# A change to a kernel

A Trainium2 kernel in raw Bass. Each change is traced through the code before it is run; then its result is given, and at the end why.

## The inputs

From the reference program:

~~~python
D_MODEL = 1024
BATCH = 1
SEQ = 512
DEPTH = 2
HEAD_DIM = 64
A_HEADS = 8
A_KV_HEADS = 2
B_HEADS = 8
B_KV_HEADS = 2
IDX_HEADS = 8
IDX_DIM = 64
WINDOW = 128
BLOCK = 128
TOPK_MAX = 256
ROPE_THETA = 10000.0
D_FF = ((-(-8 * D_MODEL // 3)) + 255) // 256 * 256
ALPHA = (2.0 * DEPTH) ** 0.25
BETA = (8.0 * DEPTH) ** -0.25
A_Q = A_HEADS * HEAD_DIM
A_KV = A_KV_HEADS * HEAD_DIM
B_Q = B_HEADS * HEAD_DIM
B_KV = B_KV_HEADS * HEAD_DIM
I_Q = IDX_HEADS * IDX_DIM
I_K = IDX_DIM
I_W = IDX_HEADS
_PIECES = [A_Q, A_KV, A_KV, B_Q, B_KV, B_KV, I_Q, I_K]
SPLITS = [int(v) for v in np.cumsum(_PIECES)]
D_IN = SPLITS[-1] + I_W
kernel_name = "hybrid_swa_sink_dsa_deepnorm_adaln"
_drawn_inputs = setup_inputs
def setup_inputs(seed: int = 0) -> dict:
    key = jax.random.key(seed)
    ks = jax.random.split(key, 20)
    f32 = jnp.float32
    nrm = lambda k, shape, s: jax.random.normal(k, shape, f32) * s
    x = nrm(ks[0], (BATCH, SEQ, D_MODEL), 1.0)
    c = nrm(ks[1], (BATCH, D_MODEL), 1.0)
    offset = jax.random.randint(ks[2], (BATCH, 1), 0, 1024, dtype=jnp.int32)
    positions = offset + jnp.arange(SEQ, dtype=jnp.int32)[None, :]
    w_ada = nrm(ks[3], (DEPTH, D_MODEL, 6 * D_MODEL), 0.5 * D_MODEL ** -0.5)
    b_ada = nrm(ks[4], (DEPTH, 6 * D_MODEL), 0.01)
    col_scale = np.ones((D_IN,), np.float32)
    col_scale[SPLITS[1]:SPLITS[2]] = BETA
    col_scale[SPLITS[4]:SPLITS[5]] = BETA
    w_in = nrm(ks[5], (DEPTH, D_MODEL, D_IN), D_MODEL ** -0.5) * jnp.asarray(col_scale)
    attn_sinks = nrm(ks[6], (DEPTH, A_HEADS), 1.0)
    g_a = 1.0 + nrm(ks[7], (DEPTH, A_Q), 0.02)
    g_b = 1.0 + nrm(ks[8], (DEPTH, B_Q), 0.02)
    w_o = nrm(ks[9], (DEPTH, A_Q + B_Q, D_MODEL), BETA * (A_Q + B_Q) ** -0.5)
    ln1_g = 1.0 + nrm(ks[10], (DEPTH, D_MODEL), 0.02)
    ln1_b = nrm(ks[11], (DEPTH, D_MODEL), 0.02)
    w_gate = nrm(ks[12], (DEPTH, D_MODEL, D_FF), D_MODEL ** -0.5)
    w_up = nrm(ks[13], (DEPTH, D_MODEL, D_FF), D_MODEL ** -0.5)
    w_down = nrm(ks[14], (DEPTH, D_FF, D_MODEL), BETA * D_FF ** -0.5)
    ln2_g = 1.0 + nrm(ks[15], (DEPTH, D_MODEL), 0.02)
    ln2_b = nrm(ks[16], (DEPTH, D_MODEL), 0.02)
    return {"x": x, "c": c, "positions": positions, "w_ada": w_ada, "b_ada": b_ada,
            "w_in": w_in, "attn_sinks": attn_sinks, "g_a": g_a, "g_b": g_b, "w_o": w_o,
            "ln1_g": ln1_g, "ln1_b": ln1_b, "w_gate": w_gate, "w_up": w_up, "w_down": w_down,
            "ln2_g": ln2_g, "ln2_b": ln2_b}
def setup_inputs(seed=0):
    import zlib
    import numpy as np
    out = dict(_drawn_inputs(seed))
    spreads = {}
    factors = {'attn_sinks': 4.013, 'g_a': 6.032, 'g_b': 5.72}
    for name, (base, spread) in spreads.items():
        noise = np.random.default_rng([zlib.crc32(name.encode()), seed]).standard_normal(out[name].shape)
        drawn = base * np.exp(spread * noise) if base else spread * noise
        out[name] = __import__('jax').numpy.asarray(drawn.astype(out[name].dtype))
    for name, factor in factors.items():
        out[name] = (out[name] * factor).astype(out[name].dtype)
    return out
~~~

## The kernel

This version passes the check below. Parts that the changes do not touch are left out, as marked.

~~~python
from contextlib import ExitStack
import numpy as np
import concourse.bass as bass
from concourse import mybir
F32 = mybir.dt.float32
F32R = mybir.dt.float32r
I32 = mybir.dt.int32
ALU = mybir.AluOpType
ACT = mybir.ActivationFunctionType
P = 128
D_MODEL, SEQ, DEPTH = 1024, 512, 2
HD = 64
HEADS = 8
KV_HEADS = 2
PAIRS = HEADS // KV_HEADS
TOPK = min(256, SEQ // 4)
D_FF = ((-(-8 * D_MODEL // 3)) + 255) // 256 * 256
ALPHA = (2.0 * DEPTH) ** 0.25
LN_EPS, RMS_EPS = 1e-5, 1e-6
ROPE_THETA = 10000.0
T = SEQ // P
KD = D_MODEL // P
HALF = D_MODEL // 2
FC = D_FF // P
FG = (12, FC - 12)
PW = 1024
CW = (512, 328, 512, 256, 512)
CK = (2, 2, 2, 4, 2)
CP = tuple(KD // k for k in CK)
C0P = tuple(sum(CP[:c]) for c in range(5))
WO_P = sum(CP)
GU_P = (WO_P + 8, WO_P + 8 + 2 * FG[0] + FG[0])
DN_P = (GU_P[0] + 2 * FG[0], GU_P[1] + 2 * FG[1])
NP = DN_P[1] + FG[1]
RING = 4
assert NP % RING == 0 and NP == 92 and D_MODEL == 1024 and SEQ == 512
PHASES = [(C0P[c], CP[c]) for c in range(5)] + [(WO_P, 4), (WO_P + 4, 4)]
for _g in range(2):
    PHASES += [(DN_P[_g], FG[_g] // 2), (DN_P[_g] + FG[_g] // 2, FG[_g] // 2)]
# ... lines 40 to 46 stand in the diff
A_BANK, C_BANK, E_BANK, GU_TEMP = (0, 1), 2, (4, 3), (6, 7)
def own_units():
    units = [("G1", 0), ("X", 0)]
    for f in range(SEVEN_F):
        units += [("S4", f - 1)] if f > 0 else []
        units += [("X", f + 1)] if f + 1 < SEVEN_F else []
    return units + [("S4", SEVEN_F - 1)]
OWN_UNITS = own_units()
SUMS = ("S2", "S4")
UNITS = [("A", t) for t in range(T)] + [("B", 0), ("B", 1), ("B", 3), ("B", 2)]
IDX_TILES = (3, 2, 1)
WO0_ORDER = (0, 3, 1, 2)
SC_AT = (None, 0, 256, 640)
SC_W = 1152
P_RING = 4
QB_BANK = 5
QB_FREE = 40
REDUCE_AT = 36
PAIRS_FROM = 48
PT_RING = 4
DVE_HEADS = (3, 7)
LAG_T, LAG_V = 3, 5
LAG_NORM, LAG_ROOT, LAG_SCALE, LAG_Y, LAG_SPLIT = 6, 7, 8, 11, 12
QB_FRONT = 3
QB_STEPS = (None,) * QB_FRONT + (1,) + tuple(4 + 5 * n // 2 for n in range((T - 1) * CP[4]))
ROPE_AT = tuple(QB_STEPS[CP[4] * t + CP[4] - 1] + 2 for t in range(T))
QB_AT = (9, 21, 30, 45)
ASIDE = range(2 * KD + 4, 3 * KD)
WO_AT = (42, 47, 52, 57)
GATE_AT = 63
GAIN_AT = (39, 44, 49, 54, 58, 60, 62, 64)
AFFINE_AT = (4, 8, 18, 28)
EARLY_ROUNDS = 2
INDEX_ROUNDS = 3
ROUNDS_AT = {1: [5 * n // 2 for n in range(TOPK // 8 - EARLY_ROUNDS)],
             2: [8, 12, 16, 19, 24, 26, 29] + [39, 41, 43, 46, 48, 50, 52],
             3: [1 + 13 * n // 4 for n in range(TOPK // 8 - EARLY_ROUNDS - INDEX_ROUNDS)]}
ROUND_TILES = {i: [t for t in IDX_TILES if i in ROUNDS_AT[t]] for i in range(64)}
MASKS_AT = {36: (1,), 41: (3,), 54: (2,)}
SH1, SC1, SH2, SC2, GT1, GT2 = range(6)
ADA_ORDER = ((0, SH1), (0, SC1), (0, SH2), (0, GT1), (0, SC2), (1, SH1), (1, SC1), (1, SH2), (1, SC2),
             (0, GT2), (1, GT1), (1, GT2))
ADA_COLUMNS = 8
SUM_FIRST = ((1, 3, 5, 7), (8, 9, 10))
VECTOR_FIRST = ((0, 2, 4, 6), (11, 12, 13, 14, 15))
MOD_WIDE = (P, 64)
TAKEN = -3.3e38
CUT = -3.1e38
NEG = -1.0e38
def keys_of(unit):
    kind, t = unit
    lo = max(t - 1, 0) * P if kind == "A" else 0
    return lo, (t + 1) * P
def build_trunk(nc, x, c_col, positions, inv_freq, weights, w_ada, b_ada, b_gate, ln_col, ln_row, sinks, g_col, out):
    with ExitStack() as ctx:
        def sb(name, shape, dt=F32, on=ctx):
            return on.enter_context(nc.sbuf_tensor(name, shape, dt))
        def sem(name):
            return ctx.enter_context(nc.semaphore(name))
        bank = [ctx.enter_context(nc.psum_tensor(f"bank{i}", [P, 512], F32)) for i in range(8)]
        w_raw = sb("w_raw", [P, RING, PW])
        w_hi = sb("w_hi", [P, RING, PW], F32R)
        w_lo = sb("w_lo", [P, RING, PW], F32R)
        xs = sb("xs", [P, T, D_MODEL])
        with ExitStack() as behind:
# ... lines 112 to 278 left out
        t_hi_ready = sem("t_hi_ready")
        t_lo_ready = sem("t_lo_ready")
# ... lines 281 to 357 left out
        def seven(l, g):
            return g == 1 and l in SEVEN
        def lap7(l):
            return SEVEN.index(l)
        def at_f(l, f):
            return lap7(l) * SEVEN_F + f + 1
        def at_p3(l, f):
            return lap7(l) * (SEVEN_F - 1) + f + 1
        def at_own(l, kind, f):
            return lap7(l) * len(OWN_UNITS) + OWN_UNITS.index((kind, f)) + 1
        def at_sum(l, kind, f):
            return lap7(l) * 2 * SEVEN_F + 2 * f + SUMS.index(kind) + 1
# ... lines 370 to 455 left out
        def _(pool):
# ... lines 457 to 522 left out
            def input_sums(l):
# ... lines 524 to 536 left out
                pool.wait_ge(t_raw, 4 * lap7(l) + 2)
# ... lines 538 to 583 left out
            for l in range(DEPTH):
# ... lines 585 to 640 left out
                if l == 0:
                    base = 5 * KD + RING
                    turns = FG[0] // 2 - int(0 in SEVEN)
# ... lines 644 to 649 left out
                    if l not in SEVEN:
                        ada_fetch(6 * DEPTH * KD)
                if l in SEVEN:
# ... lines 653 to 664 left out
        def _(pe):
# ... lines 666 to 1032 left out
                    elif i < 64 and i % 2 == 0:
                        pair_scores(l, i // 8, i % 8)
                    if 0 <= i - LAG_T < 64:
                        transpose_p(l, (i - LAG_T) // 8, (i - LAG_T) % 8)
                    if i in QB_STEPS:
                        project_qb(l, QB_STEPS.index(i) // CP[4], QB_STEPS.index(i) % CP[4])
                    if 0 <= i - LAG_V < 64:
                        head_values(l, (i - LAG_V) // 8, (i - LAG_V) % 8)
                    if i == 64 + LAG_V:
                        pe.wait_ge(masked, at_head(l, 7, 7))
                        spread_gate(l, 0, 4)
                    if i - 64 - LAG_V in (0, 1):
                        out_first(l, WO0_ORDER[i - 64 - LAG_V])
                    if i in QB_AT:
                        transpose_q(l, 4, QB_AT.index(i), in_bank2)
                        in_bank2 = ("qb", QB_AT.index(i))
                    if (i - LAG_Y) % 8 == 7 and i > LAG_Y:
                        transpose_y(l, (i - LAG_Y) // 8, in_bank2)
                        in_bank2 = ("y", (i - LAG_Y) // 8)
            def gate_up_seven(l):
                parts = {"G1": (hT_hi, hT_lo, b11), "G2": (hT_hi, hT_lo, b21), "S4": (hT_hi, hT_lo, b22),
                         "S3": (hT_hi, hT_lo, b12)}
                rows = {"S1": (t1_hi, t1_lo), "S2": (t2_hi, t2_lo), "U2": (t4_hi, t4_lo)}
                def product(dst, kind, f, first, last):
                    if kind in rows:
                        m_hi, m_lo = rows[kind]
                    else:
                        hi, lo, block = parts[kind]
                        m_hi, m_lo = hi[(slice(None),) + block], lo[(slice(None),) + block]
                    hi, lo = unit_in(w_hi, kind, f), unit_in(w_lo, kind, f)
                    if kind in ("S2", "G2"):
                        pe.wait_ge(hi_ready, converted(l, gate_piece(f)))
                    elif kind == "U2" or (kind == "G1" and f > 0):
                        pe.wait_ge(hi_ready, converted(l, up_piece(f - (kind == "G1"))))
                    else:
                        pe.wait_ge(unit_hi, at_own(l, "X" if kind in ("S1", "S3") else kind, f))
                    for k in range(KD // 2):
                        w = hi[:, k * P:(k + 1) * P]
                        pe.matmul(dst, w, m_hi[:, k, :], start=first and k == 0, stop=False,
                                  skip_group_check=not first)
                        pe.matmul(dst, w, m_lo[:, k, :], start=False, stop=False, skip_group_check=not first)
                    if kind in ("S2", "G2"):
                        pe.wait_ge(lo_ready, converted(l, gate_piece(f)))
                    elif kind == "U2" or (kind == "G1" and f > 0):
                        pe.wait_ge(lo_ready, converted(l, up_piece(f - (kind == "G1"))))
                    else:
                        pe.wait_ge(unit_lo, at_own(l, "X" if kind in ("S1", "S3") else kind, f))
                    for k in range(KD // 2):
                        m = pe.matmul(dst, lo[:, k * P:(k + 1) * P], m_hi[:, k, :], start=False,
                                      stop=last and k == KD // 2 - 1, skip_group_check=not first)
                    return m
                def a_sum(f):
                    return bank[A_BANK[f % 2]][:, 0:COLS]
                c_sum = bank[C_BANK][:, 0:COLS]
                def e_sum(f):
                    return bank[E_BANK[f % 2]][:, 0:COLS]
                def p1(f):
                    if f >= 2:
                        pe.wait_ge(gu1_ready, at_f(l, f - 2))
                    product(a_sum(f), "G1", f, True, True).then_inc(p1_done, 1)
                def p6(f):
                    if f == 0:
                        pe.wait_ge(t_lo_ready, 4 * lap7(l) + 2)
                    pe.wait_ge(c_seeded, at_f(l, f))
                    product(a_sum(f), "S2", f, False, True).then_inc(p6_done, 1)
                def p7(f):
                    if f == 0:
                        pe.wait_ge(t_lo_ready, 4 * lap7(l) + 4)
                    pe.wait_ge(p16_taken, at_f(l, f))
                    product(a_sum(f), "S3", f, False, True).then_inc(p7_done, 1)
                def p4(f):
                    pe.wait_ge(p167_taken, at_f(l, f))
                    product(a_sum(f), "U2", f, False, True).then_inc(p4_done, 1)
                def p2(f):
                    pe.wait_ge(c_seeded, at_f(l, f))
                    product(c_sum, "G2", f, False, True).then_inc(p2_done, 1)
                def p5(f):
                    if f == 0:
                        pe.wait_ge(t_lo_ready, 4 * lap7(l) + 1)
                        pe.wait_ge(z_done, at_z(l, DN01, 0))
                    if f >= 2:
                        pe.wait_ge(gate2_summed, at_f(l, f - 2))
                    product(e_sum(f), "S1", f, True, True).then_inc(p5_done, 1)
                def p3(f):
                    pe.wait_ge(up2_summed, at_f(l, f))
                    m = product(e_sum(f), "S4", f, False, True)
                    if f < SEVEN_F - 1:
                        m.then_inc(p3_done, 1)
                    else:
                        m.then_inc(piece_used, 3)
                pe.wait_ge(z_done, at_z(l, DN00, T - 1))
                for part in (p1, p5, p6, p2, p7):
                    part(0)
                for f in range(1, SEVEN_F):
                    p1(f)
                    p4(f - 1)
                    p6(f)
                    if f == SEVEN_F - 1:
                        pe.wait_ge(p4_done, at_f(l, f - 1))
                        nc.tensor.sem_inc(piece_used, 2 * SEVEN_F - 3)
                    p2(f)
                    p7(f)
                    p5(f)
                    p3(f - 1)
                p4(SEVEN_F - 1)
                p3(SEVEN_F - 1)
            def gate_up(l, g):
                s0 = slot(l, GU_P[g])
                b0 = GU_BANK[g]
                def first_product(j, half):
                    cols = slice(half * 256, (half + 1) * 256)
                    dst = bank[b0 + j][:, cols]
                    s = (s0 + j) % RING
                    def product_of(w_part, h_part, first=False, last=False):
                        for k in range(KD):
                            m = pe.matmul(dst, w_part[:, s, k * P:(k + 1) * P], h_part[:, k, cols],
                                          start=first and k == 0, stop=last and k == KD - 1)
                        return m
                    if half == 0:
                        pe.wait_ge(gate_read if j % 2 == 0 else gu_ready, gu_before(l, g) + j // 2 + 1)
                        pe.wait_ge(z_done, at_z(l, WO1, j))
                        pe.wait_ge(hi_ready, converted(l, GU_P[g] + j))
                    if j == 0:
                        pe.wait_ge(h_hi, at_tile(2 * l + 1, 2 * half + 1))
                    product_of(w_hi, hT_hi, first=True)
                    if j == 0:
                        pe.wait_ge(lo_ready, converted(l, GU_P[g]))
                        product_of(w_lo, hT_hi)
                        pe.wait_ge(h_lo, at_tile(2 * l + 1, 2 * half + 1))
                        return product_of(w_hi, hT_lo, last=True)
                    product_of(w_hi, hT_lo)
                    pe.wait_ge(lo_ready, converted(l, GU_P[g] + j))
                    return product_of(w_lo, hT_hi, last=True)
                def wait_turn(j, i):
                    pe.wait_ge(hi_ready, i * 4 + converted(l, GU_P[g] + j))
                    pe.wait_ge(lo_ready, i * 4 + converted(l, GU_P[g] + j))
                    pe.wait_ge(gate_read if j % 2 == 0 else gu_ready, i * 2 + (gu_before(l, g) + j // 2 + 1))
                def product(j, cols):
# ... lines 1171 to 1200 left out
            def down(l, g, half):
# ... lines 1202 to 1206 left out
                def wait_tile(t):
# ... lines 1208 to 1217 left out
                    elif q == DN10:
                        pe.wait_ge(z_done, at_z(l, DN01, t))
                        if l in SEVEN and t == 0:
                            pe.wait_ge(gate2_summed, at_f(l, SEVEN_F - 2))
                        elif l in SEVEN and t >= 2:
# ... lines 1223 to 1302 left out
        def _(act):
# ... lines 1304 to 1454 left out
            def split_input(l, n):
                hi, raw = ((t1_hi[:], t1_b), (t2_hi[:], t2_b), (t4_hi[:], t4_b),
                           (hT_hi[(slice(None),) + b12], hT_lo_raw[(slice(None),) + b12]))[n]
                act.wait_ge(t_raw, 4 * lap7(l) + (2, 2, 3, 4)[n])
                if n == 1:
                    act.wait_ge(gt_spread, 2 * l + 2)
                elif n == 2 and l == 0:
                    act.wait_ge(ada_used, ring_place(6 * DEPTH * KD - KD))
                nc.scalar.activation(hi, raw, ACT.Copy).then_inc(t_hi_ready, 1)
# ... lines 1464 to 1576 left out
            for dst, src in ((modb[:], b_ada), (lnc[:], ln_col), (gcol[:], g_col)):
                act.dma_start(dst, src).then_inc(small_in, 16)
            act.dma_start(nsink[:], sinks.to_broadcast([P, DEPTH, HEADS])).then_inc(small_in, 16)
            act.wait_ge(c_in, 16)
            nc.scalar.activation(cc[:, 1, :], cc[:, 0, :], ACT.Silu).then_inc(rope_table, 1)
            nc.scalar.sem_inc(gate_read, 2)
            act.wait_ge(rope_table, 1)
            for n in SUM_FIRST[0] + SUM_FIRST[1]:
                act.wait_ge(ada_first_in[n], 16)
                nc.scalar.activation(first_ada[n], first_ada[n], ACT.Copy, scale=cc[:, 1, n % KD:n % KD + 1])\
                    .then_inc(ada_scaled, 1)
            act.wait_ge(rope_angle, 1)
            nc.scalar.activation(angles[:, 1, 0:256], bank[5][:, 0:2 * P], ACT.Sin).then_inc(rope_table, 1)
            convert(0, 1)
            build_h(0, 0, 4, 0)
            convert(0, 2)
            for t in range(1, T):
                build_h(0, t, 4, (None, 3, 4, 4)[t])
            for l in range(DEPTH):
                for c in range(2):
                    if c == 1 and l == 0:
                        for n in range(4):
                            convert(l, C0P[1] + 2 + n)
                            scale_aside(n)
                    if c == 1:
                        convert(l, C0P[2] + 2)
                    for t in range(T):
                        if (l, c) != (0, 0):
                            evacuate(l, c, t)
                        if c == 0 and t == 1:
                            convert(l, C0P[1] + 2)
                    if (l, c) != (0, 0):
                        convert(l, C0P[c + 1] + 3 + c)
                for t in range(T):
                    copy_q(l, 0, t)
                convert(l, C0P[3] + 1)
                copy_keys(l, 1)
                for n in range(6):
                    for h in range(4):
                        relu(l, n // 2, 4 * (n % 2) + h)
                    if n == 0:
                        convert(l, C0P[3] + 2)
                    elif n <= T:
                        evacuate(l, 2, n - 1)
                convert(l, C0P[4] + 3)
                for t in range(T):
                    evacuate(l, 3, t)
                for t in range(T):
                    copy_q(l, 2, t)
                convert(l, C0P[4] + 4)
                nc.scalar.activation(exp_first[:], ident[:, 0:1], ACT.Exp)
                copy_keys(l, 3)
                attention(l)
                for t in range(T):
                    convert(l, WO_P + 4 + t + 1)
                for t in range(2):
                    build_h(2 * l + 1, t, 0, 0)
                convert(l, GU_P[0] + 3)
                for t in range(2, T):
                    build_h(2 * l + 1, t, 0, GU_P[0] + 4)
                feed(l, 0)
                act.wait_ge(h_lo, at_tile(2 * l + 1, T - 1))
                act.wait_ge(h_hi, at_tile(2 * l + 1, T - 1))
                act.dma_start(scratch[:], b_gate[2 * l + 1].to_broadcast([P, D_MODEL])).then_inc(gate_in[1], 16)
                if l in SEVEN:
                    for n, upto in enumerate((DN_P[0] + 8, DN_P[0] + 9, DN_P[0] + 10, DN_P[0] + 11)):
                        convert(l, upto)
                        split_input(l, n)
                    convert(l, GU_P[1])
                    feed_seven(l)
                else:
                    convert(l, GU_P[1] + 4)
                    feed(l, 1)
                convert(l, NP)
                if l + 1 < DEPTH:
                    for t in range(2):
                        build_h(2 * l + 2, t, 4, 0)
                    convert(l + 1, 3)
                    for t in range(2, T):
                        build_h(2 * l + 2, t, 4, 4)
            n = rs_index(DEPTH - 1, 12 + T - 1)
            nc.scalar.activation(exp_first[:], ident[:, 0:1], ACT.Sqrt)
            act.wait_ge(rs_asked, n + 1)
            nc.scalar.activation(rs_out[:, n:n + 1], rs_in[:, n:n + 1], ACT.Sqrt).then_inc(last_root, 1)
        @block.vector
        def _(dve):
            steps = [0]
            top_step = {t: 0 for t in IDX_TILES}
            conv = [0]
            def step(ins):
                steps[0] += 1
                ins.then_inc(dve_step, 1)
                dve.wait_ge(dve_step, steps[0])
            def convert(l, upto):
                while conv[0] < min(l * NP + upto, DEPTH * NP):
                    p = conv[0]
                    dve.wait_ge(hi_ready, p + 1)
                    if WO_P + 4 <= p % NP < WO_P + 8:
                        dve.wait_ge(weight_gained, 8 * l + p % NP - WO_P + 1)
                        dve.wait_ge(lo_ready, p)
                    nc.vector.tensor_tensor(w_lo[:, p % RING, :], w_raw[:, p % RING, :],
                                            w_hi[:, p % RING, :].bitcast(F32), ALU.subtract).then_inc(lo_ready, 1)
                    conv[0] += 1
            def ada_group(g, k0=0, k1=KD):
                for k in range(k0, k1):
                    n = g * KD + k
                    if k > 0:
                        dve.wait_ge(ada_used, ring_place(n))
                    ada_piece(n, k, g)
            def first_vector(g):
                for i, n in enumerate(VECTOR_FIRST[g]):
                    if (g, i) == (0, 1):
                        dve.wait_ge(pos_in, 16 * 2)
                        rope_tables()
                    dve.wait_ge(ada_first_in[n], 16)
                    for half in range(2):
                        cols = slice(half * HALF, (half + 1) * HALF)
                        done = 8 * g + 2 * i + half
                        out = ada_acc[:, g, cols] if n == VECTOR_FIRST[g][-1] else bank[half][:]
                        c = cc[:, 1, n % KD:n % KD + 1]
                        if i == 0:
                            if g > 0:
                                dve.wait_ge(ada_half, 8)
                            m = nc.vector.tensor_scalar(out, first_ada[n][:, cols], c, None, ALU.mult)
                        else:
                            dve.wait_ge(ada_half, done - 1)
                            m = nc.vector.scalar_tensor_tensor(out=out, in0=first_ada[n][:, cols], scalar=c,
                                                               in1=bank[half][:], op0=ALU.mult, op1=ALU.add)
                        m.then_inc(ada_half, 1)
            def ada_piece(n, k, g):
                dve.wait_ge(ada_in[n % RING], 16 * ring_lap(n))
                acc = ada_acc[:, acc_of(g), :]
                if k == 0:
                    if g == 11:
                        dve.wait_ge(gt_spread, 2)
# ... lines 1712 to 1994 left out
            def attention(l):
                for i in range(64 + LAG_SPLIT):
# ... lines 1997 to 2011 left out
                        if on_dve(u, h):
                            copy_p(l, u, h)
                    for lag, part in ((LAG_NORM, norm_y), (LAG_ROOT, ask_root), (LAG_SPLIT, split_y)):
                        if (i - lag) % 8 == 7 and i > lag:
                            part(l, (i - lag) // 8)
                    if i == 64 + LAG_ROOT:
                        take_gate(l, 0, 4)
                        if l == 0:
                            ada_group(4, 0, 4)
                        residual(l, WO0, WO0_ORDER[0], True)
                        if l == 0:
                            ada_group(4, 4, 7)
                conv[0] += 4
            def feed(l, g):
                p0 = GU_P[g]
                f0 = gu_before(l, g)
                s0 = slot(l, p0)
                with_ada = (l, g) == (0, 0)
                def low_half(i, j):
                    s = (s0 + j) % RING
                    dve.wait_ge(hi_ready, i * 4 + converted(l, p0 + j))
                    nc.vector.tensor_tensor(w_lo[:, s, :], w_raw[:, s, :], w_hi[:, s, :].bitcast(F32),
                                            ALU.subtract).then_inc(lo_ready, 1)
                def ada_pieces(i, acc, k0, k1):
                    for k in range(k0, k1):
                        n = 4 * KD + k
                        dve.wait_ge(ada_in[n % RING], i * (16 * KD // RING) + 16 * ring_lap(n))
                        if k == 0:
                            m = nc.vector.tensor_scalar(acc, ada_w[:, n % RING, :], cc[:, 1, 0:1], None, ALU.mult)
                        else:
                            dve.wait_ge(ada_used, i * KD + ring_place(n))
                            m = nc.vector.scalar_tensor_tensor(out=acc, in0=ada_w[:, n % RING, :],
                                                               scalar=cc[:, 1, k:k + 1], in1=acc,
                                                               op0=ALU.mult, op1=ALU.add)
                        m.then_inc(ada_used, 1)
                for i0, i1 in ((0, 1), (1, 5), (5, 6)) if with_ada else ((0, FG[g] // 2),):
                    with dve.Fori(i0, i1) as i:
                        for f in range(2):
                            if with_ada and i0 > 0:
                                ada_pieces(i, ada_acc[:, acc_of(4 + i0), :], 4 * f, 4 * f + 4)
                            low_half(i, 2 * f + 4)
                            dve.wait_ge(piece_used, i * 4 + used(l, p0 + 2 * f + 1))
                            dve.wait_ge(gate_read, i * 2 + (f0 + f + 1 + 2))
                            nc.vector.tensor_tensor(gu[:, f, :], bank[GU_BANK[g] + 2 * f + 1][:], silu_g[:, f, :],
                                                    ALU.mult).then_inc(gu_ready, 1)
                            low_half(i, 2 * f + 5)
                            dve.wait_ge(gu_hi_ready, i * 2 + (f0 + f + 1))
                            at = bass.ds(i * 2 + f, 1)
                            nc.vector.tensor_tensor(gu_lo[:, at, :], gu[:, f:f + 1, :],
                                                    gu_hi[:, at, :].bitcast(F32), ALU.subtract)\
                                .then_inc(gu_lo_ready, 1)
                            dve.wait_ge(gu_lo_ready, i * 2 + (f0 + f + 1))
                        if with_ada and i1 == 5:
                            dve.wait_ge(mod_reduced, i + 4)
                            for half in range(2):
                                nc.vector.tensor_reduce(mod_sum[:, 4 * half:4 * half + 4],
                                                        bank[2 + half][:].rearrange("p (k s) -> p k s", k=4),
                                                        mybir.AxisListType.X, ALU.add).then_inc(mod_summed, 1)
                            dve.wait_ge(mod_summed, i * 2)
                            nc.vector.tensor_tensor(mod[:, bass.ds(i + 4, 1), :], mod_sum[:].unsqueeze(1),
                                                    modb[:, bass.ds(i + 4, 1), :], ALU.add).then_inc(mod_taken, 1)
                if with_ada:
                    dve.wait_ge(mod_taken, ADA_COLUMNS)
                conv[0] += 4 * (FG[g] // 2)
            def split_input(l, n):
                hi, lo, raw = ((t1_hi[:], t1_lo[:], t1_b), (t2_hi[:], t2_lo[:], t2_b), (t4_hi[:], t4_lo[:], t4_b),
                               tuple(x[(slice(None),) + b12] for x in (hT_hi, hT_lo, hT_lo_raw)))[n]
                dve.wait_ge(t_raw, 4 * lap7(l) + (2, 3, 3, 4)[n])
                dve.wait_ge(t_hi_ready, 4 * lap7(l) + n + 1)
                nc.vector.tensor_tensor(lo, raw, hi.bitcast(F32), ALU.subtract).then_inc(t_lo_ready, 1)
            def sum_weights(l, f):
                gate, up = w_raw[:, slot(l, gate_piece(f)), :], w_raw[:, slot(l, up_piece(f)), :]
                raw_ready(dve, l, up_piece(f))
                raw_ready(dve, l, gate_piece(f))
                nc.vector.tensor_tensor(x_row[:, HALF:PW], up[:, 0:HALF], up[:, HALF:PW], ALU.add).then_inc(x_summed, 1)
                nc.vector.tensor_tensor(x_row[:, 0:HALF], gate[:, 0:HALF], up[:, 0:HALF], ALU.subtract)\
                    .then_inc(x_summed, 1)
            def low_first(l):
                dve.wait_ge(unit_hi, at_own(l, "G1", 0))
                nc.vector.tensor_tensor(unit_in(w_lo, "G1", 0), w_raw[:, slot(l, gate_piece(0)), 0:HALF],
                                        unit_in(w_hi, "G1", 0).bitcast(F32), ALU.subtract).then_inc(unit_lo, 1)
            def low_y(l, f):
                dve.wait_ge(hi_ready, converted(l, up_piece(f - 1)))
                src, dst = y_views(l, f, w_lo)
                nc.vector.tensor_tensor(dst, src, y_views(l, f, w_hi)[1].bitcast(F32), ALU.subtract)\
                    .then_inc(lo_ready, 1)
            def low_z(l, f):
                dve.wait_ge(hi_ready, converted(l, gate_piece(f)))
                dve.wait_ge(weights_summed, at_sum(l, "S4", f))
                nc.vector.tensor_tensor(both_in(w_lo, "S2", f), w_raw[:, slot(l, gate_piece(f)), :],
                                        both_in(w_hi, "S2", f).bitcast(F32), ALU.subtract).then_inc(lo_ready, 1)
            def low_x(l, f):
                dve.wait_ge(unit_hi, at_own(l, "X", f))
                nc.vector.tensor_tensor(both_in(w_lo, "S1", f), x_row, both_in(w_hi, "S1", f).bitcast(F32),
                                        ALU.subtract).then_inc(unit_lo, 1)
                dve.wait_ge(unit_lo, at_own(l, "X", f))
            def low_s4(l, f):
                dve.wait_ge(unit_hi, at_own(l, "S4", f))
                nc.vector.tensor_tensor(unit_in(w_lo, "S4", f), s4_row[f % 2], unit_in(w_hi, "S4", f).bitcast(F32),
                                        ALU.subtract).then_inc(unit_lo, 1)
            def low_last_u2(l):
                f = SEVEN_F - 1
                dve.wait_ge(hi_ready, converted(l, up_piece(f)))
                nc.vector.tensor_tensor(unit_in(w_lo, "U2", f), w_raw[:, slot(l, up_piece(f)), HALF:PW],
                                        unit_in(w_hi, "U2", f).bitcast(F32), ALU.subtract).then_inc(lo_ready, 1)
            def feed_seven(l):
                def gu_temp(f):
                    return bank[GU_TEMP[f % 2]]
                def sum_gate2(f):
                    if f < SEVEN_F - 1:
                        dve.wait_ge(p3_done, at_p3(l, f))
                    else:
                        dve.wait_ge(piece_used, used(l, DN_P[1] - 1))
                    dve.wait_ge(p16_taken, at_f(l, f))
                    nc.vector.tensor_tensor(silu_out[:, COLS:SEQ], bank[E_BANK[f % 2]][:, 0:COLS], p16_copy[f % 2],
                                            ALU.add).then_inc(gate2_summed, 1)
                def sum_up2(f):
                    dve.wait_ge(p5_done, at_f(l, f))
                    dve.wait_ge(p167_taken, at_f(l, f))
                    nc.vector.tensor_tensor(gu_temp(f)[:, COLS:SEQ], bank[E_BANK[f % 2]][:, 0:COLS], p167_copy,
                                            ALU.add).then_inc(up2_summed, 1)
                def multiply_first(f):
                    dve.wait_ge(p4_done, at_f(l, f))
                    dve.wait_ge(silu1_done, at_f(l, f))
                    nc.vector.tensor_tensor(gu_temp(f)[:, 0:COLS], bank[A_BANK[f % 2]][:, 0:COLS],
                                            silu_out[:, 0:COLS], ALU.mult).then_inc(gu1_ready, 1)
                def multiply_second(f):
                    dve.wait_ge(gate_read, gu_before(l, 1) + f + 1 + 2)
                    dve.wait_ge(up2_summed, at_f(l, f))
                    nc.vector.tensor_tensor(gu_temp(f)[:, COLS:SEQ], gu_temp(f)[:, COLS:SEQ], silu_out[:, COLS:SEQ],
                                            ALU.mult).then_inc(gu_ready, 1)
                def low_half(f):
                    dve.wait_ge(gu_hi_ready, gu_before(l, 1) + f + 1)
                    nc.vector.tensor_tensor(gu_lo[:, f, :], gu_temp(f)[:], gu_hi[:, f, :].bitcast(F32), ALU.subtract)\
                        .then_inc(gu_lo_ready, 1)
                    dve.wait_ge(gu_lo_ready, gu_before(l, 1) + f + 1)
                sum_weights(l, 1)
# ... lines 2149 to 2202 left out
            for l in range(DEPTH):
                convert(l, 4)
                if l == 0:
                    for t in range(2):
                        rope_direct(t)
                    convert(l, C0P[1] + 1)
                    ada_group(2, 0, 2)
                    convert(l, C0P[1] + 2)
                    for t in range(2, T):
                        rope_direct(t)
                    convert(l, C0P[1] + 3)
                    ada_group(2, 2, 4)
                    convert(l, C0P[1] + 4)
                    ada_group(3, 0, 2)
                    convert(l, C0P[2] + 1)
                    ada_group(3, 2, 4)
                convert(l, C0P[2] + 2)
                for t in range(T):
                    rope(l, 1, t)
                convert(l, C0P[3])
                if l == 0:
                    dve.wait_ge(aside_summed, 2)
                    ada_group(3, 4, 8)
                for n in range(6):
                    for h in range(4):
                        add_index_head(l, n // 2, 4 * (n % 2) + h)
                    if n < 2:
                        convert(l, C0P[3] + n + 1)
                    if n >= 6 - INDEX_ROUNDS:
                        top_max(3)
                        top_replace(3)
                convert(l, C0P[4] + 3)
                top_rounds(0, EARLY_ROUNDS)
                convert(l, C0P[4] + 4)
                attention(l)
                residual(l, WO0, WO0_ORDER[1], True)
                if l == 0:
                    ada_group(4, 7)
                residual(l, WO0, WO0_ORDER[2], True)
                convert(l, WO_P + 8)
                residual(l, WO0, WO0_ORDER[3], True)
                if l == 0:
                    take_mod(4, 7)
                    h_coefficients(1)
                else:
                    h_coefficients(3)
                last_tiles(l, WO1, 0)
                feed(l, 0)
                if l == 0:
                    h_coefficients(2)
                affine(2 * l + 1, 0)
                affine(2 * l + 1, 1)
                convert(l, DN_P[0] + 5)
                take_gate(l, 1, 4)
                for t in range(2, T):
                    affine(2 * l + 1, t)
                    convert(l, DN_P[0] + 4 + t)
                for half in range(2):
                    q = DN00 + half
                    if l not in SEVEN:
                        convert(l, PHASES[q][0] + PHASES[q][1] + (3, 2)[half])
                    elif half == 0:
                        convert(l, DN_P[0] + 6)
                        if l == 0:
                            ada_group(10, 0, 4)
                        convert(l, DN_P[0] + 9)
                        split_input(l, 0)
                    else:
                        convert(l, DN_P[0] + 10)
                        split_input(l, 1)
                        split_input(l, 2)
                        convert(l, DN_P[0] + 11)
                        split_input(l, 3)
                        if l == 0:
                            ada_group(10, 4)
                        sum_weights(l, 0)
                        convert(l, GU_P[1])
                        low_first(l)
                        low_z(l, 0)
                        low_x(l, 0)
                    for t in range(T):
                        residual(l, q, t, True)
                    if (l, half) == (0, 0) and l not in SEVEN:
                        ada_group(10)
                if l in SEVEN:
                    feed_seven(l)
                else:
                    convert(l, GU_P[1] + 4)
                    feed(l, 1)
                convert(l, DN_P[1] + 5)
                if l == 0:
                    if l in SEVEN:
                        dve.wait_ge(p6_done, at_f(l, SEVEN_F - 1))
                    ada_group(11)
                for t in range(T):
                    convert(l, DN_P[1] + 5 + t)
                    residual(l, DN10, t, False)
                convert(l, NP)
                if l + 1 < DEPTH:
                    last_tiles(l, DN11, 4)
                else:
                    for t in range(T):
                        residual(l, DN11, t, False)
                        moments(l, 1, t)
                        output_tile(t)
def weight_pieces(w_in, w_o, w_gate, w_up, w_down):
    a_q, a_k, a_v, b_q, b_k, b_v, i_q, i_k, i_w = np.split(
        w_in, np.cumsum([512, 128, 128, 512, 128, 128, 512, 64]), axis=-1)
    chunks = [i_q, np.concatenate([i_k, b_k, b_v, i_w], -1), paired(a_q, -1),
              np.concatenate([a_k, a_v], -1), paired(b_q, -1)]
    out = np.zeros((DEPTH, NP, P, PW), np.float32)
    w_o = np.concatenate([paired(w_o[:, :512], 1), paired(w_o[:, 512:], 1)], 1)
    for c, w in enumerate(chunks):
        for j in range(CP[c]):
            for kk in range(CK[c]):
                k = j * CK[c] + kk
                out[:, C0P[c] + j, :, kk * CW[c]:(kk + 1) * CW[c]] = w[:, k * P:(k + 1) * P]
    for half in range(2):
        cols = slice(half * HALF, (half + 1) * HALF)
        for k in range(KD):
            out[:, WO_P + 4 * half + k // 2, :, (k % 2) * 512:(k % 2 + 1) * 512] = w_o[:, k * P:(k + 1) * P, cols]
    f0 = 0
    for g in range(2):
        for f in range(FG[g]):
            cols = slice((f0 + f) * P, (f0 + f + 1) * P)
            for i, w in enumerate((w_gate, w_up)):
                out[:, GU_P[g] + 2 * f + i] = w[:, :, cols].reshape(DEPTH, KD, P, P).transpose(0, 2, 1, 3)\
                    .reshape(DEPTH, P, PW)
            for half in range(2):
                out[:, DN_P[g] + half * FG[g] // 2 + f // 2, :, (f % 2) * 512:(f % 2 + 1) * 512] = \
                    w_down[:, cols, half * HALF:(half + 1) * HALF]
        f0 += FG[g]
    return out.reshape(DEPTH * NP, P, PW)
def paired(a, axis):
    axis = axis % a.ndim
    n = a.shape[axis] // HEADS
    s = a.shape
    b = a.reshape(s[:axis] + (KV_HEADS, PAIRS, n) + s[axis + 1:])
    return np.swapaxes(b, axis, axis + 1).reshape(s)
def kernel(x, c, positions, w_ada, b_ada, w_in, attn_sinks, g_a, g_b, w_o,
           ln1_g, ln1_b, w_gate, w_up, w_down, ln2_g, ln2_b):
    import concourse.bacc as bacc
# ... lines 2345 to 2356 left out
    before = np.concatenate([np.stack([one, zero])[None], rows[:-1]])
# ... lines 2358 to 2381 left out
~~~

## The check

Each version is built for the chip and then run in the instruction-level simulator with its race detector on. The run must end, and the outputs must be finite and agree with the reference within bounds. A version can fail by a data race, a semaphore race, a deadlock, NaN or inf, wrong values, a read of memory that it has not written, or a refusal by the build. The simulator fills memory that was never written with NaN and refuses most reads of bytes that still belong to an earlier tile. The race detector takes semaphore waits and drains, with what follows from them, as order. Queue order serves between TensorE's matmuls and transposes, except in the row-tile case below; on another engine it does not order a compute instruction's write after an earlier compute instruction's read, whatever the distance. It also counts as data races, when nothing orders them, two engines on one PSUM bank and 32-partition quadrant, reads included; two matmuls from different row tiles of one tiling mode into one bank and quadrant; and two Pool instructions in which different Q7 cores both read or both write the same 16 partitions, the cores being counted from each operand's start partition. A wait on an engine's compute instruction covers its earlier compute instructions. Most reads of SBUF or PSUM bytes last written under another tensor's name are refused, padding included.

## Change 1, to the kernel above

~~~diff
--- before.py
+++ after.py
@@ -40,7 +40,7 @@
 WO0, WO1, DN00, DN01, DN10, DN11 = range(5, 11)
 BANKS = {0: 0, 1: 4, 2: 0, 3: 0, WO0: 0, WO1: 4, DN00: 0, DN01: 4, DN10: 4, DN11: 0}
 GU_BANK = (4, 0)
-SEVEN = (1,)
+SEVEN = (0, 1)
 SEVEN_F = FG[1]
 UNIT_ROWS = HALF
 COLS = SEQ // 2
~~~

### Trace

1. There is one hunk: `SEVEN = (1,)` becomes `SEVEN = (0, 1)`. It touches every `l in SEVEN` test and `lap7(l)`. Layer 0 becomes lap 0 and layer 1 becomes lap 1. For layer 0's second group it switches on `input_sums`, `split_input`, `sum_weights`, `low_first`/`low_z`/`low_x`, `gate_up_seven` and `feed_seven`. The pool's `turns = FG[0] // 2 - int(0 in SEVEN)` goes from 6 to 5, and `ada_fetch(6 * DEPTH * KD)` under `l not in SEVEN` is skipped for layer 0. The semaphores include `t_raw`, `t_hi_ready`, `t_lo_ready`, `unit_hi`, `p1_done` and `ada_used`. No tensor changes its shape in the printed lines.

2. Do the lap counts fit two laps? `FG = (12, 10)`, so `SEVEN_F` = 10. `at_f(0, f)` runs 1..10 and `at_f(1, f)` runs 11..20. `at_sum` takes 20 per lap, and `split_input` uses `4 * lap7(l) + n + 1`: 1..4, then 5..8. PE issues p3 for f = 0..8 with `p3_done`, nine per lap, matching `lap7(l) * (SEVEN_F - 1)`. These formulas are consistent for lap 0.

3. What runs in layer 0 only? Two places combine `l in SEVEN` with `l == 0`, and neither was executed before the change. On DVE, `ada_group(10)` is split into `ada_group(10, 0, 4)` and `ada_group(10, 4)`. On ACT, `split_input` gains `elif n == 2 and l == 0: act.wait_ge(ada_used, ring_place(6 * DEPTH * KD - KD))`.

4. What value does that ACT wait need? 6·2·8 − 8 = 88, so it is `ring_place(88)`; piece 88 is the first of group 11. The body of `ring_place` is left out, but its use fixes its steps. `ada_group` does `dve.wait_ge(ada_used, ring_place(n))` before each piece with k > 0, which adds to the accumulator that piece n − 1 wrote. `feed` uses `i * KD + ring_place(n)`, a step of eight per group. So within these groups `ring_place(n)` rises by one per ring piece, and `ring_place(88)` = `ring_place(84)` + 4.

5. The count by hand, with the first 16 pieces in `first_ada` and `ASIDE` = 20..23 outside the ring: group 2 through `ada_group(2, 0, 2)` and `(2, 2, 4)` gives 4; group 3 gives 8, total 12; group 4 gives 8, total 20; `feed(0, 0)` covers groups 5 to 9, trips i = 1..5, 40 more, total 60. `ada_group(10, 0, 4)` brings 64, and `ada_group(10, 4)` brings 68. By this count ACT's wait needs the 88 − 16 − 4 = 68 ring pieces before piece 88. Even if the offset were otherwise, the wait would still need the four pieces 84..87.

6. Does DVE issue those pieces before needing ACT's result? In half 0 it runs `ada_group(10, 0, 4)`, `convert(l, DN_P[0] + 9)`, `split_input(l, 0)`, then the four residuals. In half 1 the order is `convert(l, DN_P[0] + 10)`, `split_input(l, 1)`, `split_input(l, 2)`, `convert(l, DN_P[0] + 11)`, `split_input(l, 3)`, and only then `ada_group(10, 4)`.

7. DVE's `split_input(0, 2)` does `dve.wait_ge(t_hi_ready, 4 * lap7(l) + n + 1)`, which is `t_hi_ready` ≥ 3. The increments come from ACT's `split_input`, one each for n = 0, 1, 2. The third is attached to the activation behind the wait on `ada_used`. ACT therefore stands at 64 of 68 ring pieces with `t_hi_ready` at 2, while DVE stands at 2 of 3 with pieces 84..87 still ahead in its stream.

8. Could another engine free either side? The printed increment of `ada_used` is DVE's `m.then_inc(ada_used, 1)`, and `ada_group`'s own waits count that same sequence; an increment that `ring_place` does not count would make its wait for piece n − 1 unsound. Pool can fetch pieces 84..87, but it does not consume them. The Trainium skill describes the VectorE and ScalarE queues as strict FIFO, so `ada_group(10, 4)` cannot overtake the blocked subtraction.

9. Remaining places: `input_sums` and the pool's lines 644 to 649 are left out and not judged. For layer 1, `n == 2 and l == 0` is false, which fits the passing version. The wait `gt_spread` ≥ 2·0 + 2 for n = 1 in layer 0 concerns the gate spread before the cycle, and its producer is left out.

10. Forecast: a cycle of ACT on `ada_used` and DVE on `t_hi_ready` in layer 0, on every schedule. Numerical drift in layer 0's seven-product form would matter only after this point, so the stop is expected first.

Verdict before the run: it deadlocks (chance of passing: 5 in 100).

### Result

The version deadlocked.

~~~text
DeadlockException: Deadlock detected!
simulate(): machine quiescent with 43 timeline(s) still parked — deadlock:
  core 0 I-12009: parked on SemWait { wait: SyncWait { sync_type: semaphore, id: 207, ant_name: Some("t_hi_ready"), wait_mode: sem_ge_imm, wait_value: Some(3), wait_reg: None }, receive_overhead_ns: 7 }
  core 0 I-13844: parked on SemWait { wait: SyncWait { sync_type: semaphore, id: 137, ant_name: Some("lo_ready"), wait_mode: sem_ge_reg, wait_value: None, wait_reg: Some("SP_tmp_83") }, receive_overhead_ns: 0 }
  core 0 I-3345: parked on SemWait { wait: SyncWait { sync_type: semaphore, id: 136, ant_name: Some("hi_ready"), wait_mode: sem_ge_imm, wait_value: Some(61), wait_reg: None }, receive_overhead_ns: 29 }
[cut]
~~~

## Trying a fix

Steps 6 and 7 of the trace found this: `t_hi_ready` ≥ 3 is DVE's wait in `split_input(0, 2)`, with `ada_group(10, 4)` still behind it. A repair must consume pieces 84..87 before that wait and keep ACT's wait on `ada_used`, which likely protects memory under `t4_hi`.

~~~diff
--- before.py
+++ after.py
@@ -2271,9 +2271,9 @@
                         convert(l, DN_P[0] + 10)
                         split_input(l, 1)
+                        if l == 0:
+                            ada_group(10, 4)
                         split_input(l, 2)
                         convert(l, DN_P[0] + 11)
                         split_input(l, 3)
-                        if l == 0:
-                            ada_group(10, 4)
                         sum_weights(l, 0)
                         convert(l, GU_P[1])
~~~

DVE now raises `ada_used` by 4, from 64 to 68 ring pieces, before it asks for the third `t_hi_ready`, so ACT can pass its wait. No count changes, and layer 1 is untouched. The risk is in Pool's left-out lines: the fetch of pieces 84..87 must not itself wait for a later split. Layer 0's seven-product form may also hide a race, a later deadlock around `ada_group(11)`, or too large a numerical error, so the odds are moderate. Chance of passing: 56 in 100.

The patched version passed the check.

The pass confirms that consuming pieces 84..87 before DVE's `split_input(l, 2)` removes the cycle, and that Pool can supply them there. It does not show what ACT's kept wait protects: `t4_hi` was a guess at left-out lines. The patch cures the fault; the patched version was not run on a chip. In layer 0 it gives up doing splits 2 and 3 ahead of these four accumulations. Directly before `split_input(l, 1)` also stands ahead of the blocked wait, but that place was not run, and Pool's left-out lines decide whether the pieces can arrive there.

## Why change 1 failed

The deciding rule is in the code: two in-order streams stop for good when each waits for a count that stands behind the other's wait. Neither wait can then be met on any schedule. A chip would hang too; the Trainium skill's page "Debugging Trainium Hangs" names unsatisfiable semaphore waits. In the earlier passing kernel `SEVEN = (1,)` kept layer 0 out of this branch.

The trace in hindsight. Steps 4 to 7 decided it, and their count of ring pieces holds.

Step 3 is false in "Two places combine `l in SEVEN` with `l == 0`". Besides the group 10 split and ACT's wait, DVE also gains `dve.wait_ge(p6_done, at_f(l, SEVEN_F - 1))` before `ada_group(11)`: three newly run in the printed lines, beside Pool's two tests under its `if l == 0:`, which step 1 names. It lies after the deadlock, and the patched version gets through it.

The count of 68 rested on the left-out body of `ring_place`, inferred from its uses, and step 8 inferred that no unseen line adds to `ada_used` an increment that `ring_place` does not count. If so, the two runs bracket the wait: 64 ring pieces did not satisfy ACT's wait, and 68 did, since the patched version has counted no more when DVE asks for the third split. Step 9's doubt about `gt_spread` for n = 1 is settled: DVE got past `t_hi_ready` 2. The numerical drift that step 10 mentions stays within the bounds.

To carry over. When a constant switches a layer onto a path with its own layer-only wait, count what that wait needs and check that the producing engine issues those instructions before it waits, directly or through another engine, for anything that stands behind that wait. As far as this wait goes, results that the other engine gives before it may be waited for.
